# A change to a kernel

A Trainium2 kernel in raw Bass. Each change is traced through the code before it is run; then its result is given, and at the end why.

## The inputs

From the reference program:

~~~python
D_MODEL = 1024
BATCH = 1
SEQ = 1024
DEPTH = 2
DEC_BATCH = 8
DEC_SEQ = 8
PAST_LEN = 1024
PAGE_SIZE = 128
H_A = 4
DH_A = D_MODEL // 8
W_A = H_A * DH_A
CHUNK_A = 64
DH = 64
ROT_DIM = DH // 4
ROPE_THETA = 500000.0
BLK = 128
DIL_WINDOWS = (128, 512, 2048)
DIL_RATES = (1, 4, 16)
N_DIL = 3
H_B = D_MODEL // (2 * DH)
W_B = H_B * DH
H_C = D_MODEL // DH
KV_C = 2
WIN_C = 128
D_FF = 4 * D_MODEL
N_AB = (DEPTH + 1) // 2
N_C = DEPTH // 2
ALPHA = (2.0 * DEPTH) ** 0.25
BETA = (8.0 * DEPTH) ** -0.25
LN_EPS = 1e-5
IN_AB = 4 * W_A + 2 * H_A + 3 * N_DIL * W_B
OUT_AB = W_A + W_B
IN_C = (H_C + 2 * KV_C) * DH
OUT_C = H_C * DH
kernel_name = 'hybrid_mlstm_dilated_swa_decoder_step'
_drawn_inputs = setup_inputs
def setup_inputs(seed: int = 0) -> dict:
    key = jax.random.key(seed)
    ks = jax.random.split(key, 24)
    def nrm(k, shape, scale):
        return jax.random.normal(k, shape, jnp.float32) * scale
    b_gate = jnp.concatenate([nrm(ks[10], (N_AB, H_A), 0.1),
                              jnp.linspace(3.0, 6.0, H_A, dtype=jnp.float32)[None, :] + nrm(ks[11], (N_AB, H_A), 0.1)], axis=-1)
    return {
        'x_prompt': nrm(ks[0], (BATCH, SEQ, D_MODEL), 1.0),
        'x_sample': nrm(ks[1], (DEC_BATCH, DEC_SEQ, D_MODEL), 1.0),
        'state_mlstm_C': nrm(ks[2], (N_AB, DEC_BATCH, H_A, DH_A, DH_A), DH_A ** -0.5),
        'state_mlstm_n': nrm(ks[3], (N_AB, DEC_BATCH, H_A, DH_A), 0.5),
        'state_mlstm_m': nrm(ks[4], (N_AB, DEC_BATCH, H_A), 1.0),
        'cache_dil1_kv': nrm(ks[5], (N_AB, DEC_BATCH, min(DIL_WINDOWS[0], PAST_LEN), 2, H_B, DH), 1.0),
        'cache_dil2_kv': nrm(ks[6], (N_AB, DEC_BATCH, min(DIL_WINDOWS[1], PAST_LEN), 2, H_B, DH), 1.0),
        'cache_dil3_kv': nrm(ks[7], (N_AB, DEC_BATCH, min(DIL_WINDOWS[2], PAST_LEN), 2, H_B, DH), 1.0),
        'cache_swa_kv': nrm(ks[8], (N_C, DEC_BATCH, min(WIN_C, PAST_LEN), 2, KV_C, DH), 1.0),
        'w_in_ab': nrm(ks[9], (N_AB, D_MODEL, IN_AB), D_MODEL ** -0.5),
        'b_gate_ab': b_gate,
        'w_out_ab': nrm(ks[12], (N_AB, OUT_AB, D_MODEL), BETA * OUT_AB ** -0.5),
        'w_in_c': nrm(ks[13], (N_C, D_MODEL, IN_C), D_MODEL ** -0.5),
        'sinks_c': nrm(ks[14], (N_C, H_C), 0.5),
        'w_out_c': nrm(ks[15], (N_C, OUT_C, D_MODEL), BETA * OUT_C ** -0.5),
        'ln1_g': 1.0 + nrm(ks[16], (DEPTH, D_MODEL), 0.05),
        'ln1_b': nrm(ks[17], (DEPTH, D_MODEL), 0.02),
        'ln2_g': 1.0 + nrm(ks[18], (DEPTH, D_MODEL), 0.05),
        'ln2_b': nrm(ks[19], (DEPTH, D_MODEL), 0.02),
        'w_up': nrm(ks[20], (DEPTH, D_MODEL, D_FF), D_MODEL ** -0.5),
        'w_down': nrm(ks[21], (DEPTH, D_FF, D_MODEL), BETA * D_FF ** -0.5),
    }
def setup_inputs(seed=0):
    import zlib
    import numpy as np
    out = dict(_drawn_inputs(seed))
    spreads = {}
    factors = {'sinks_c': 8.0}
    for name, (base, spread) in spreads.items():
        noise = np.random.default_rng([zlib.crc32(name.encode()), seed]).standard_normal(out[name].shape)
        drawn = base * np.exp(spread * noise) if base else spread * noise
        out[name] = __import__('jax').numpy.asarray(drawn.astype(out[name].dtype))
    for name, factor in factors.items():
        out[name] = (out[name] * factor).astype(out[name].dtype)
    return out
~~~

## The kernel

This version passes the check below. Parts that the changes do not touch are left out, as marked.

~~~python
# ... lines 1 to 3 stand in the diff
from concourse import mybir
F32 = mybir.dt.float32
F32R = mybir.dt.float32r
ALU = mybir.AluOpType
ACT = mybir.ActivationFunctionType
AX = mybir.AxisListType
P = 128
D = 1024
KT = D // P
SEQ = 1024
NT = SEQ // P
BD, TD = 8, 8
NS = BD * TD
PAST = 1024
HA, DA = 4, 128
WA = HA * DA
HB, DH = 8, 64
WB = HB * DH
NG = 3
# ... lines 23 to 35 left out
def constants():
# ... lines 37 to 83 left out
    at, cols = {}, 0
    for name, a in c.items():
        at[name] = (cols, a.shape[1])
# ... lines 87 to 92 left out
    def __init__(self, sem, per=1, credit=0, pre=0):
        self.sem, self.per, self.credit, self.pre = sem, per, credit, pre
# ... lines 95 to 98 left out
class Phase:
    def __init__(self, nc, env):
        self.nc, self.env, self.stack, self.given = nc, env, ExitStack(), []
    def enter_context(self, manager):
        self.given.append(self.stack.enter_context(manager))
        return self.given[-1]
# ... lines 105 to 140 left out
        self.full_sem, self.free_sem, self.at, used = [], [], {}, {}
# ... lines 142 to 157 left out
        b, before = self.at[key]
        return self.full_sem[b], before + 1
    def free(self, *key):
        b, before = self.at[key]
        return self.free_sem[b], before + 1
    def empty(self, *key):
        b, before = self.at[key]
        return self.free_sem[b], before
@own_semaphores
def attention(nc, env, name, groups, cfg):
    H, QW, KW, swa = cfg["heads"], cfg["qw"], cfg["kw"], cfg["sinks"] is not None
    CHUNKS, SLOTS = cfg["chunks"], cfg["slots"]
    ZW = sum(w for w, _ in CHUNKS)
    COL = [sum(w for w, _ in CHUNKS[:c]) for c in range(len(CHUNKS))]
    NCH = len(CHUNKS)
# ... lines 173 to 177 left out
    TILES = NT + 1
    N = TILES * len(groups)
    HALVES = H // 8
    tiled = cfg["x_tiles"] is not None
# ... lines 182 to 197 left out
    def uses():
        for n in range(-2, N):
# ... lines 200 to 227 left out
            if attends(n):
                for b in range(HALVES):
# ... lines 230 to 241 stand in the diff
        rt_loaded = sem("rt_loaded")
        o_stored = [sem(f"o_stored{i}") for i in range(2)]
        kv_stored = [sem(f"kv_stored{i}") for i in range(6)]
        s_stored, sink_loaded = sem("s_stored"), sem("sink_loaded")
        x_hi, x_lo, w_hi, w_lo = sem("x_hi"), sem("x_lo"), sem("w_hi"), sem("w_lo")
        max_ready, exp_done, roped = (sem(nm) for nm in ("max_ready", "exp_done", "roped"))
# ... lines 248 to 273 stand in the diff
            if swa:
                own = prob[:, :, :].rearrange("p h k -> p (h k)").rearrange("p (k n) -> p k n", k=KT)
                return (*cfg["slots"], own)[c]
# ... lines 277 to 285 stand in the diff
            return src[:, halves_of_k[half], :] if tiled else src
        def x_count(n):
            return sum(16 for m in range(n % 2, n + 1, 2) if m >= given)
        def kv_parts(n):
            i, keep = n % TILES, group(n)["kv_tiles"]
# ... lines 291 to 296 left out
        with nc.Block() as block:
            @block.sync
            def _(sp):
                def load_x(n):
                    i = n % TILES
                    if tiled:
                        sp.dma_start(xn[n % 2][:, :], cfg["x_tiles"][n // TILES, i]).then_inc(x_loaded[n % 2], 16)
                        return
# ... lines 305 to 314 stand in the diff
                    g, i = group(n), n % TILES
# ... lines 316 to 319 left out
                def store_o(n):
                    g, i = group(n), n % TILES
# ... lines 322 to 328 left out
                if swa:
                    sp.dma_start(sinkb[:, :], cfg["sinks"].to_broadcast([P, H])).then_inc(sink_loaded, 16)
                if swa:
                    for ready in cfg["x_stored"]:
                        sp.wait_ge(*ready)
# ... lines 334 to 348 stand in the diff
                    if attends(n - 1):
                        for b in range(HALVES):
                            sp.wait_ge(*banks.free(n - 1, "o" if swa else "back", b))
                        store_o(n - 1)
                    if (n + 1) % TILES == NT and n + 2 < N:
                        sp.wait_ge(*lo_count((n + 2) // TILES, 0, 1))
                        cfg["load_chunk"](sp, (n + 2) // TILES, 2, staged((n + 2) // TILES, 2))
# ... lines 356 to 370 left out
                    if follow and n == 2:
                        for c in range(2):
                            sp.wait_ge(*lo_count(0, c, 1))
                        for u in range(4):
                            follow["load_w"](sp, u)
                    if n + 1 < N:
# ... lines 377 to 382 left out
                        if i == 1 and g + 1 < len(groups):
                            load_rope(g + 1)
                            for c in range(2):
                                sp.wait_ge(*lo_count(g, 1 + c, 1))
                                cfg["load_chunk"](sp, g + 1, c, staged(g + 1, c))
                        if i == 1 and g + 1 == len(groups) and cfg["prefetch"]:
                            for c in range(NCH):
                                sp.wait_ge(*lo_count(g, c, 1))
# ... lines 391 to 403 left out
            def _(pe):
# ... lines 405 to 442 left out
                        transposes([oT[0][:, 4 * b + u, :] for u in range(4)], P, n, "back", b)
# ... lines 444 to 459 stand in the diff
                            passes = sample_passes(xT[n % 2][0][:, k, :], hi, lo, k == KT - 1)
                        for q, (xp, wp, w) in enumerate(passes):
                            last = pe.matmul(bank(n, "z", c)[0:w, 0:CHUNKS[c][0]], xp, wp,
# ... lines 463 to 519 left out
            def _(act):
                def evacuate(dst, cols, *key):
                    act.wait_ge(*banks.full(*key))
                    nc.scalar.copy(dst, bank(*key)[:, 0:cols]).then_inc(banks.free(*key)[0], 1)
                def x_out(n):
                    rows = rows_of(n)
                    if tiled:
                        act.wait_ge(x_loaded[n % 2], x_count(n))
                        if n >= 2:
                            act.wait_ge(*banks.full(n - 2, "z", NCH - 1))
                    for half in range(2):
                        if not tiled:
                            act.wait_ge(*banks.full(n, "x", half))
                        nc.scalar.copy(xT[n % 2][0][:, halves_of_k[half], 0:rows], raw_x(n, half)[:, :, 0:rows]).then_inc(x_hi, 1)
                def round_weights(g, c):
                    act.wait_ge(cfg["w_sems"][g][c], 16)
# ... lines 536 to 542 stand in the diff
                        if h % 4 == 0:
                            act.wait_ge(max_ready, index(n) * (H // 4) + h // 4 + 1)
                        e = nc.scalar.activation(prob[:, h, 0:w], prob[:, h, 0:w], ACT.Exp, bias=nmx[:, h:h + 1], scale=SCALE,
                                                 accum_out=o[:, MX + H + h:MX + H + h + 1])
                        if h % 2 and not swa:
                            e.then_inc(exp_done, 1)
# ... lines 549 to 556 stand in the diff
                        x_out(1)
                for n in range(-1, N):
                    if attends(n):
                        exponentials(n)
                    if n + 1 < N and (n + 1) % TILES == NT and n + 2 < N:
                        for c in range(2):
                            round_weights((n + 2) // TILES, c)
# ... lines 564 to 567 left out
                    if follow and n == NT - 1:
                        act.wait_ge(*banks.full(NT, "z", NCH - 1))
# ... lines 570 to 587 left out
            def _(dve):
# ... lines 589 to 591 left out
                    ins.then_inc(dve_step, 1)
                    dve.wait_ge(dve_step, steps[0])
# ... lines 594 to 608 stand in the diff
                    dve.wait_ge(*banks.full(n, "z", c))
                    at = 0
                    for kind, a, w in CHUNKS[c][1]:
# ... lines 612 to 614 left out
                        if n >= back and not attends(n - back):
                            dve.wait_ge(s_stored, 32 * ((n - back) // TILES + 1))
# ... lines 617 to 646 left out
                def maxima(n, part):
                    w, o = P * spans(n), osb[index(n) % 2]
                    mask = cst(group(n)["mask"])[:, 2 * P - w:2 * P]
                    if swa and n == 0 and part == 0:
                        dve.wait_ge(*lo_count(0, 2, 1))
# ... lines 652 to 683 left out
                def scale_probs(n, part):
                    w, o, hs = P * spans(n), osb[n % 2], slice(8 * part, 8 * part + 8)
# ... lines 686 to 688 left out
                    dve.tensor_tensor(prob[:, hs, 0:w], prob[:, hs, 0:w],
                                      rden[:, hs].rearrange("p (h o) -> p h o", o=1).broadcast_to([P, 8, w]), ALU.mult).then_inc(scaled, 1)
# ... lines 691 to 698 stand in the diff
                        maxima(n, 0)
                    if attends(n - 1) and not swa:
                        o_out(n - 1)
                    if n >= 0 and n % TILES == NT and n + 1 < N:
                        rest_of_weights((n + 1) // TILES, 2)
# ... lines 704 to 737 left out
def mlstm(nc, env, cfg):
    EDGES = cfg["edges"]
    NCH, U = len(EDGES) - 1, 4
    KINDS = (("q", 0, WA), ("k", WA, 2 * WA), ("v", 2 * WA, 3 * WA), ("o", 3 * WA, 4 * WA), ("gate", 4 * WA, 4 * WA + 2 * HA))
    Q_T, K_T, G_T, C_T = 0, 1, 2, 3
    w_sems, cst = cfg["w_sems"], env["cst"]
# ... lines 744 to 748 left out
    with ExitStack() as ctx:
        def sb(nm, shape, dt=F32):
            return ctx.enter_context(nc.sbuf_tensor(f"m_{nm}", shape, dt))
        def sem(nm):
            return env["sems"].enter_context(nc.semaphore(f"m_{nm}"))
        xn = [sb(f"xn{i}", [P, D]) for i in range(2)]
# ... lines 755 to 769 left out
        cols = sb("cols", [P, P])
# ... lines 771 to 773 left out
        kw = sb("kw", [P, HA, P])
# ... lines 775 to 781 left out
        W_AT = [EDGES[c + 1] - EDGES[c] for c in range(NCH)]
        late = ExitStack()
        def sb_late(nm, shape):
            return late.enter_context(nc.sbuf_tensor(f"m_{nm}", shape, F32))
# ... lines 786 to 802 left out
        with ExitStack() as first:
            w_raw = [first.enter_context(nc.sbuf_tensor(f"m_w{c}_raw", [P, KT, W_AT[c]], F32)) for c in range(3)] + cfg["raw"]
# ... lines 805 to 810 left out
        w_hi, w_lo, x_hi, x_lo = sem("w_hi"), sem("w_lo"), Count(sem("x_hi"), 2), Count(sem("x_lo"), 2)
        z_full, z_free = Count(sem("z_full"), NCH), Count(sem("z_free"), NCH, credit=2)
        abs_ready, log_ready, z_ready = (Count(sem(s)) for s in ("abs_ready", "log_ready", "z_ready"))
        rows_ready, d_full, s_full = (Count(sem(s)) for s in ("rows_ready", "d_full", "s_full"))
        cols_ready, masked, w_ready, sw_ready = (Count(sem(s)) for s in ("cols_ready", "masked", "w_ready", "sw_ready"))
# ... lines 816 to 821 stand in the diff
        loaded, m0_loaded, s_cleared = sem("s_loaded"), sem("s_m0_loaded"), sem("s_cleared")
# ... lines 823 to 828 left out
        def ps(nm):
            return ctx.enter_context(nc.psum_tensor(f"m_{nm}", [P, 512], F32))
# ... lines 831 to 842 left out
        def raw_x(par, half, rows=P):
# ... lines 844 to 850 left out
        halves_of_k = [slice(0, KT // 2), slice(KT // 2, KT)]
        with nc.Block() as block:
            @block.sync
            def _(sp):
                later_tiles = cfg["x"][1:NT + 1].rearrange("(i two) p c -> two i p c", two=2)
                def load(par, tile):
                    sp.dma_start(xn[par][:, :], tile).then_inc(x_loaded[par], 16)
                sp.dma_start(biasb[:, :], cfg["bias"].to_broadcast([P, 2 * HA])).then_inc(bias_loaded, 16)
                load(0, cfg["x"][0])
                for half, ks in enumerate(halves_of_k):
                    cfg["load_first"](sp, ks, w_raw[0][:, ks, :], first_half if half == 0 else w_sems[0])
# ... lines 862 to 870 left out
                def load_state():
                    sp.wait_ge(z_full.sem, z_full.done(NT, NCH - 1))
# ... lines 873 to 879 stand in the diff
                        load(par ^ 1, later_tiles[par, i + 1])
                    elif par == 1:
# ... lines 882 to 884 left out
                sp.wait_ge(x_lo.sem, x_lo.done(0, 1))
# ... lines 886 to 914 left out
            def _(pe):
                def project(n, par, chunks):
                    for c in chunks:
                        pe.wait_ge(z_free.sem, z_free.done(n, c, back=2))
                        for k in range(KT):
                            if isinstance(n, int) and n == 0 and k % (KT // 2) == 0:
                                pe.wait_ge(w_lo, 2 * c + k // (KT // 2) + 1)
                            hi, lo = w_high[c][:, k, :], w_low[c][:, k, :]
# ... lines 923 to 930 left out
                def sample_transposes():
                    pe.wait_ge(z_free.sem, z_free.done(NT, NCH - 1))
# ... lines 933 to 1037 left out
            def _(act):
# ... lines 1039 to 1041 left out
                def x_out(i, par, rows=P):
                    act.wait_ge(x_loaded[par], 16 * (i + 1))
                    for half in range(2):
                        nc.scalar.copy(xT_hi[par][:, 4 * half:4 * half + 4, 0:rows], raw_x(par, half, rows)).then_inc(x_hi.sem, 1)
                def round_weights(c):
                    for half, ks in enumerate(halves_of_k):
                        act.wait_ge(first_half if c == half == 0 else w_sems[c], 16)
                        nc.scalar.copy(w_high[c][:, ks, :], w_raw[c][:, ks, :]).then_inc(w_hi, 1)
# ... lines 1050 to 1061 left out
                def step(i, par, n):
# ... lines 1063 to 1066 left out
                    nc.scalar.copy(frow[:, :], tbank(par, G_T)[32:32 + HA, 0:P]).then_inc(t_free.sem, 1)
# ... lines 1068 to 1071 left out
                    nc.scalar.copy(cols[:, :], tbank(par, C_T)[:, 0:P]).then_inc(t_free.sem, 1)
# ... lines 1073 to 1085 left out
                    nc.scalar.copy(num_in[:, HA - 1, :], wide(ps_o, 1, HA - 1)).then_inc(num_copied.sem, 1)
# ... lines 1087 to 1108 left out
                nc.scalar.copy(s_cols[:, :], ps_t[1][:, 0:P]).then_inc(cols_out, 1)
# ... lines 1110 to 1116 left out
                for hh in range(2):
                    mine = slice(hh * NS, (hh + 1) * NS)
# ... lines 1119 to 1124 stand in the diff
                nc.scalar.copy(nout[:, :], ps_d[0:BD * HA, 0:P]).then_inc(nT_out, 1)
            @block.gpsimd
            def _(pool):
# ... lines 1128 to 1147 left out
                pool.wait_ge(z_full.sem, z_full.done(NT, NCH - 1))
# ... lines 1149 to 1154 left out
                pool.memset(qz[:, :, :, :], 0.0).then_inc(s_cleared, 1)
                pool.wait_ge(s_cleared, 1)
# ... lines 1157 to 1162 stand in the diff
                def link(ins):
                    steps[0] += 1
# ... lines 1165 to 1170 left out
                def z_out(n, par, chunks):
                    for c in chunks:
                        dve.wait_ge(z_full.sem, z_full.done(n, c))
                        src, lo = zbank(par, c), EDGES[c]
                        sample = isinstance(n, int) and n == NT
                        held = NS if sample else P
                        for kind, a, b in KINDS:
# ... lines 1178 to 1183 left out
                            elif kind == "v":
                                heads = slice((a - V0) // DA, (b - V0) // DA)
# ... lines 1186 to 1206 left out
                def x_rest(n, par, sample=False):
                    for half in range(2):
                        ks = slice(4 * half, 4 * half + 4)
                        dve.wait_ge(x_hi.sem, x_hi.done(n, half))
                        held = NS if sample else P
                        dst = xT_hi[par][:, ks, NS:2 * NS] if sample else xT_lo[par][:, ks, :]
                        dve.tensor_tensor(dst, raw_x(par, half, held), xT_hi[par][:, ks, 0:held].bitcast(F32), ALU.subtract).then_inc(x_lo.sem, 1)
                def rest_of_weights(c):
                    for half, ks in enumerate(halves_of_k):
                        dve.wait_ge(w_hi, 2 * c + half + 1)
                        dve.tensor_tensor(w_low[c][:, ks, :], w_raw[c][:, ks, :], w_high[c][:, ks, :].bitcast(F32), ALU.subtract).then_inc(w_lo, 1)
                def gates(n, par):
                    dve.wait_ge(z_free.sem, z_free.done(n, NCH - 1))
# ... lines 1220 to 1379 left out
    for half in range(2):
# ... lines 1381 to 1402 left out
def window_sample_and_projection(nc, env, cfg, prior_psum, prior):
# ... lines 1404 to 1431 left out
    with ExitStack() as ctx:
        def sb(nm, shape, dt=F32):
            return ctx.enter_context(nc.sbuf_tensor(f"wp_{nm}", shape, dt))
        def sem(nm):
            return env["sems"].enter_context(nc.semaphore(f"wp_{nm}"))
# ... lines 1437 to 1453 left out
        mT = [[sb(f"mT{i}_{x}", [P, KT, P], F32R) for x in ("hi", "lo")] for i in range(2)]
        wo = [sb(f"wo_{x}", [P, KT, D], F32R) for x in ("hi", "lo")]
# ... lines 1456 to 1478 left out
        ob_stored, m_hi, m_lo, w_hi, w_lo = (sem(x) for x in ("ob_stored", "m_hi", "m_lo", "w_hi", "w_lo"))
# ... lines 1480 to 1484 left out
        def ahead(n):
            return n - (NTT - X_AHEAD)
        def staged(u):
            return (mlp_tiles["unit3"][:, :] if u == 3 else W[:, u * 2048:(u + 1) * 2048]).rearrange("p (k n) -> p k n", n=512)
# ... lines 1489 to 1502 left out
        def rest_of_weights(dve, u):
            dve.wait_ge(w_hi, u + 1)
            dve.tensor_tensor(w_unit(wo[1], u), staged(u), w_unit(wo[0], u).bitcast(F32), ALU.subtract).then_inc(w_lo, 1)
# ... lines 1506 to 1525 left out
                def load_x(n):
                    sp.dma_start(acc[n][0:rows_of(n), :], cfg["x"][n * P:n * P + rows_of(n), :]).then_inc(x_loaded[n % 2], 16)
# ... lines 1528 to 1542 left out
                        cfg["prefetch"](mlp_tiles)(sp)
# ... lines 1544 to 1789 left out
        return dict(load_w=load_w, load_mix=load_mix, load_samples=load_samples, weights=weights, rest_of_weights=rest_of_weights,
                    mix_out=mix_out, mix_rest=mix_rest, emit=emit)
@own_semaphores
def sample_and_projection(nc, env, cfg):
# ... lines 1794 to 1796 left out
    BLOCKS = ((0,), (1, 2, 3, 4), (5, 6, 7, 8))
    COL = {0: 8, 1: 0, 2: 1, 3: 2, 4: 3, 5: 4, 6: 5, 7: 6, 8: 7}
# ... lines 1799 to 1821 left out
    with ExitStack() as ctx:
        def sb(nm, shape, dt=F32):
            return ctx.enter_context(nc.sbuf_tensor(f"sp_{nm}", shape, dt))
        def ps(nm):
            return ctx.enter_context(nc.psum_tensor(f"sp_{nm}", [P, 512], F32))
        def sem(nm):
            return env["sems"].enter_context(nc.semaphore(f"sp_{nm}"))
# ... lines 1829 to 1856 left out
        mT = [sb(f"mT_{x}", [P, KT, P], F32R) for x in ("hi", "lo")]
        wo = [sb(f"wo_{x}", [P, KT, D], F32R) for x in ("hi", "lo")]
# ... lines 1859 to 1871 left out
        w_hi, w_lo, q_ready, max_ready, e_done, m_hi = (
            sem(nm) for nm in ("w_hi", "w_lo", "q_ready", "max_ready", "e_done", "m_hi"))
# ... lines 1874 to 1881 left out
        with nc.Block() as block:
# ... lines 1883 to 1901 left out
                def load_x(n):
                    src = cfg["x"][n * P:(n + 1) * P, :] if n < NT else cfg["xs"]
                    sp.dma_start(xt[0:rows_of(n), :], src).then_inc(x_loaded, 16)
# ... lines 1905 to 1971 left out
            def _(pe):
# ... lines 1973 to 1999 left out
                def project(n, c):
# ... lines 2001 to 2003 left out
                    for c in (c,):
# ... lines 2005 to 2008 left out
                        for k in range(KT):
                            hi, low = (w[:, k, c * 512:(c + 1) * 512] for w in wo)
# ... lines 2011 to 2094 left out
                act.wait_ge(cfg["w_sem"], 16)
# ... lines 2096 to 2136 left out
            def _(dve):
# ... lines 2138 to 2189 left out
                def mix_rest(n):
                    rows = rows_of(n)
                    for half in range(2):
                        dve.wait_ge(m_hi, 2 * n + half + 1)
                        ks = slice(4 * half, 4 * half + 4)
# ... lines 2195 to 2209 left out
                def rest_of_weights(c):
                    cs = slice(c * 512, (c + 1) * 512)
                    dve.wait_ge(w_hi, c + 1)
                    dve.tensor_tensor(wo[1][:, :, cs], cfg["w"][:, :, cs], wo[0][:, :, cs].bitcast(F32), ALU.subtract).then_inc(w_lo, 1)
# ... lines 2214 to 2221 left out
                for n in range(NTT + 2):
# ... lines 2223 to 2254 left out
                    if n == NTT:
                        ff["x_rest"](dve, 3)
# ... lines 2257 to 2260 left out
            ff["emit"](block)
NTOK = SEQ + NS
# ... lines 2263 to 2268 stand in the diff
FT = FG // P
X_AHEAD = 4
def mlp_tensors(nc, name, sb_of, order):
    shapes = {"acc8": ([P, D], F32), "eps": ([P, 1], F32), "stage": ([P, 4 * D], F32), "unit3": ([P, 2 * D], F32)}
    for x in ("hi", "lo"):
        shapes[f"up_{x}"], shapes[f"dn_{x}"] = ([P, KT, FG], F32R), ([P, FT, D], F32R)
        for c, (_, w) in enumerate(TOK_CHUNKS):
# ... lines 2276 to 2284 left out
    return {nm: sb_of.enter_context(nc.sbuf_tensor(f"{name}_{nm}", *shapes[nm]))
            for key in order for nm in (small if key == "small" else [key])}
def mlp(nc, env, name, cfg, tiles):
# ... lines 2288 to 2293 left out
    def sem(nm):
        return env["sems"].enter_context(nc.semaphore(f"{name}_{nm}"))
    up_flat, dn_flat_raw = cfg["up_raw"], cfg["dn_raw"]
    up_raw, dn_raw = up_flat.rearrange("p (k n) -> p k n", n=FG), dn_flat_raw.rearrange("p (f n) -> p f n", f=FT)
    up, dn = ([tiles[f"{w}_{x}"] for x in ("hi", "lo")] for w in ("up", "dn"))
    xT = [[tiles[f"xT{c}_{x}"] for x in ("hi", "lo")] for c in range(len(TOK_CHUNKS))]
    acc = cfg["acc"] + ([tiles["acc8"][:, :]] if len(cfg["acc"]) == NT else [])
    hT = [[tiles[f"hT{i}_{x}"] for x in ("hi", "lo")] for i in range(2)]
# ... lines 2302 to 2309 left out
    ahead = cfg["ahead"]
# ... lines 2311 to 2313 left out
    def load_x(sp, n):
        sp.dma_start(acc[n][0:rows_of(n), :], cfg["x"][n * P:n * P + rows_of(n), :]).then_inc(x_loaded[n], 16)
# ... lines 2316 to 2339 left out
        for half in range(2):
# ... lines 2341 to 2346 left out
    def x_out(act, n):
        for half in range(2):
            act.wait_ge(t_full, 2 * n + half + 1)
            nc.scalar.copy(x_part(0, half, n), ps_d[2 * (n % 2) + half][:, :].rearrange("p (k t) -> p k t", t=P)[:, :, 0:rows_of(n)])\
                .then_inc(t_free, 1)
    def x_rest(dve, n):
        for half in range(2):
            dve.wait_ge(t_free, 2 * n + half + 1)
            dve.tensor_tensor(x_part(1, half, n), ps_d[2 * (n % 2) + half][:, :].rearrange("p (k t) -> p k t", t=P)[:, :, 0:rows_of(n)],
                              as32(x_part(0, half, n)), ALU.subtract).then_inc(x_split, 1)
# ... lines 2357 to 2369 left out
    def emit(block):
# ... lines 2371 to 2398 left out
        def _(pe):
            def hidden_unit(n, b):
                f, (t0, w) = unit(b)
                pe.wait_ge(relu_done.sem, relu_done.done(n, b, back=3))
                x_hi, x_lo = xT[b // FT]
# ... lines 2404 to 2412 left out
            def down_part(n, par, b, weights, starts, stops):
                m, c = ORDER[b // 2], b % 2
                bank = ps_d[(n % 2 * DN + b) % 4 if isinstance(n, int) else (par * DN + b) % 4]
                for f in range(FT):
                    hi, lo = (w[:, f * D + c * 512:f * D + (c + 1) * 512] for w in weights)
# ... lines 2418 to 2546 left out
        def _(dve):
# ... lines 2548 to 2620 left out
            dve.tensor_tensor(last_dn[1], last_dn_raw, as32(last_dn[0]), ALU.subtract).then_inc(last_lo, 1)
# ... lines 2622 to 2632 left out
    return dict(load_x=load_x, x_transposes=x_transposes, x_out=x_out, x_rest=x_rest, first_up_high=first_up_high, first_up_low=first_up_low, emit=emit)
def program(nc, a, o):
    with ExitStack() as ctx:
        def dram(nm, shape):
            return nc.dram_tensor(nm, shape, F32, kind="Internal").ap()
        def sem(nm):
            return ctx.enter_context(nc.semaphore(nm))
        consts = ctx.enter_context(nc.sbuf_tensor("consts", [P, RESIDENT], F32))
        front = ctx.enter_context(ExitStack())
        m_edges = (0, 3 * P, 6 * P, 10 * P, 13 * P, 4 * WA + 2 * HA)
        with ExitStack() as early:
            m_raw = [early.enter_context(nc.sbuf_tensor(f"m_w{c}_raw", [P, KT, m_edges[c + 1] - m_edges[c]], F32)) for c in (3, 4)]
        with ExitStack() as early:
# ... lines 2646 to 2651 stand in the diff
        og = [dram(f"og{g}", (SEQ, SROW)) for g in range(NG)]
        zs = dram("zs", (NS, 3 * NG * WB))
        mix = dram("mix", (SEQ + NS, D))
# ... lines 2655 to 2660 left out
        w_sems = {}
        def load_chunk(eng, dst, c, name, ranges, src):
            if name not in w_sems:
                w_sems[name] = [sem(f"w_{name}{i}") for i in range(len(ranges))]
            c0, width = ranges[c]
            eng.dma_start(dst, src.rearrange("(k p) n -> p k n", p=P)[:, :, c0:c0 + width]).then_inc(w_sems[name][c], 16)
        def load_staged(eng, slots, chunks, name, ranges, src):
            for c in chunks:
                load_chunk(eng, slots[:, :, c % 2 * 512:c % 2 * 512 + ranges[c][1]], c, name, ranges, src)
        def load_group(eng, g, chunks):
            load_staged(eng, w_group, chunks, f"g{g}", group_ranges(g), w_in)
        def load_m(eng, c, dst):
            load_chunk(eng, dst, c, "m", m_ranges, w_in)
        def load_m_first(eng, ks, dst, loaded):
            c0, width = m_ranges[0]
# ... lines 2676 to 2681 stand in the diff
        w_sems["m"] = [sem(f"w_m{c}") for c in range(len(m_ranges))]
        mlstm(nc, env, dict(
# ... lines 2684 to 2691 stand in the diff
            out_rows = out_p.rearrange("s two h d -> s two (h d)")
            def kv_rows(i, par, which):
# ... lines 2694 to 2714 left out
            return dict(rate=rate, mask="m_pair" if rate == 16 else "m_dil", rope=a["rope"][g], out=og[g], kv_tiles=("last", "odd", "all")[g],
                        kv_rows=kv_rows, spread=spread, store_sample=store_sample, copy_sample=copy_sample)
        wo_sem0 = sem("wo_loaded0")
# ... lines 2718 to 2724 stand in the diff
        zs_c = dram("zs_c", (NS, (HC + 2 * KVC) * DH))
        mixT_c = dram("mixT_c", (NT, P, D))
        mix_c = dram("mix_c", (NS, D))
# ... lines 2728 to 2745 left out
        def windowed():
# ... lines 2747 to 2759 left out
            attention(nc, env, "c", [dict(
                rate=1, mask="m_swa", rope=a["rope"][0], out=mixT_c, kv_tiles="last",
                kv_rows=lambda i, par, which: [out_p[:, which, :]], spread=spread, store_sample=store_sample, copy_sample=copy_sample)],
                dict(heads=HC, qw=HC * DH, kw=KVC * DH, sinks=a["sinks_c"][0:1, :], x_tiles=None, x=x_mid[1][0:SEQ, :],
                     xs=x_mid[1][SEQ:SEQ + NS, :], w_sems=[w_sems["c"]], out_norm=True, x_given=[w_group[:, n, :] for n in range(2)],
                     chunks=[(2 * KVC * DH, [("qk", HC * DH, KVC * DH), ("v", 0, KVC * DH)]), (512, [("qk", 0, 512)]), (512, [("qk", 512, 512)])],
                     slots=c_slots, prefetch=None, follow=projection, x_stored=[(f_sems[0][2], 16 * 5), (f_sems[0][3], 16 * 4)],
                     load_chunk=lambda sp, g, c, dst: load_chunk(sp, dst, c, "c", c_ranges, a["w_in_c"][0])))
        c_ranges = [(HC * DH, 2 * KVC * DH), (0, 512), (512, 512)]
        w_sems["c"] = [sem(f"w_c{c}") for c in range(len(c_ranges))]
# ... lines 2770 to 2774 left out
        sample_and_projection(nc, env, dict(
# ... lines 2776 to 2779 left out
            caches=[a[f"cache_dil{g + 1}_kv"][0] for g in range(NG)], zs=zs, mix=mix, og=og, w=w_group, w_sem=wo_sem0, x=xp, xs=xs,
            out=x_mid[0], g=a["ln1_g"][0:1, :], b=a["ln1_b"][0:1, :]))
        key_stack.close()
        def second_mlp(tiles, psum, x_ready, bank2_free):
            return feed_forward(1, tiles, acc=[w_group[:, n, :] for n in range(NT)], up_raw=tiles["stage"][:, 0:2 * D],
                                dn_raw=tiles["stage"][:, 2 * D:4 * D], psum=psum, ahead=X_AHEAD, x_ready=x_ready, bank2_free=bank2_free,
                                prefetch=lambda sp: None)
# ... lines 2787 to 2832 left out
~~~

## The check

Each version is built for the chip and then run in the instruction-level simulator with its race detector on. The run must end, and the outputs must be finite and agree with the reference within bounds. A version can fail by a data race, a semaphore race, a deadlock, NaN or inf, wrong values, a read of memory that it has not written, or a refusal by the build. The simulator fills memory that was never written with NaN and refuses most reads of bytes that still belong to an earlier tile. The race detector takes semaphore waits and drains, with what follows from them, as order. Queue order serves between TensorE's matmuls and transposes, except in the row-tile case below; on another engine it does not order a compute instruction's write after an earlier compute instruction's read, whatever the distance. It also counts as data races, when nothing orders them, two engines on one PSUM bank and 32-partition quadrant, reads included; two matmuls from different row tiles of one tiling mode into one bank and quadrant; and two Pool instructions in which different Q7 cores both read or both write the same 16 partitions, the cores being counted from each operand's start partition. A wait on an engine's compute instruction covers its earlier compute instructions. Most reads of SBUF or PSUM bytes last written under another tensor's name are refused, padding included.

## Change 1, to the kernel above

~~~diff
--- before.py
+++ after.py
@@ -1,3 +1,4 @@
+import math
 from contextlib import ExitStack
 import numpy as np
 import concourse.bass as bass
@@ -230,12 +231,15 @@
                     yield (n, "o", b), "c"
     with ExitStack() as ctx:
         def sb(nm, shape, dt=F32):
+            taken[0] += 4 * math.prod(shape[1:])
             return ctx.enter_context(nc.sbuf_tensor(f"{name}_{nm}", shape, dt))
         def ps(nm):
             return ctx.enter_context(nc.psum_tensor(f"{name}_{nm}", [P, 512], F32))
         def sem(nm):
             return env["sems"].enter_context(nc.semaphore(f"{name}_{nm}"))
-        given = len(cfg["x_given"])
+        taken = [0]
+        given_first = 1 if tiled else 0
+        given = given_first or len(cfg["x_given"])
         psum = [ps(f"ps_{'aaaabbcc'[b]}{b}") for b in range(8)]
         banks = Banks(sem, {"a": 4, "b": 2, "c": 2}, uses())
         x_loaded = [sem(f"x_loaded{i}") for i in range(2)]
@@ -248,26 +252,41 @@
         sk_ready, sink_done, dve_step, scaled = sem("sk_ready"), sem("sink_done"), sem("dve_step"), sem("scaled")
         follow = cfg["follow"](psum, banks) if cfg["follow"] else None
         xT = [[sb(f"xT{i}_{x}", [P, KT, P], F32R) for x in ("hi", "lo")] for i in range(2)]
+        if tiled:
+            xn = [sb(f"xn{i}", [P, D])[:, :] for i in range(2)]
         prob = sb("prob", [P, H, 2 * P])
         qk = [sb(f"qk{i}", [P, QW + KX]) for i in range(2)]
         v = [sb(f"v{i}", [P, KW]) for i in range(3)]
         kT = [sb(f"kT{i}", [P, UT, P]) for i in range(2)]
         if swa:
             sb("gap", [P, 97])
-        w_parts = [sb(f"w_{x}", [P, KT, ZW], F32R) for x in ("hi", "lo")]
+        w_all = [sb(f"w_{x}", [P, KT, ZW - given_first * CHUNKS[0][0]], F32R) for x in ("hi", "lo")]
         halves_of_k = [slice(0, KT // 2), slice(KT // 2, KT)]
         pT = sb("pT", [P, 2 * H, P])
         oT = [sb(f"oT{i}", [P, PAIRS, P]) for i in range(2 if swa else 1)]
         MX = 0 if swa else H * DH
         osb = [sb(f"o{i}", [P, MX + 2 * H]) for i in range(2)]
         qT = sb("qT", [P, QT, P])
-        xn = [t[:, :] for t in cfg["x_given"]] or [sb(f"xn{i}", [P, D])[:, :] for i in range(2)]
+        if not tiled:
+            xn = [t[:, :] for t in cfg["x_given"]]
         rt = [sb(f"rt{i}", [P, NT, 32]) for i in range(min(2, len(groups)))]
         rt_s = sb("rt_s", [P, 32])
         nmx = sb("nmx", [P, H])
         rot = sb("rot", [P, 2 * NROPE * 16])
         if swa:
             sinkb, sink8, sk, rden = (sb(nm, [P, H]) for nm in ("sinkb", "sink8", "sk", "rden"))
+        if tiled:
+            sb("gap", [P, (FIRST_PARTS - taken[0]) // 4])
+            for x in ("hi", "lo"):
+                sb(f"w0_{x}", [P, KT, CHUNKS[0][0]], F32R)
+            xT[0], w_first = cfg["ahead"]["x"], cfg["ahead"]["w"]
+        def w_part(x, c):
+            if given_first and c == 0:
+                return w_first[x]
+            at = COL[c] - given_first * CHUNKS[0][0]
+            return w_all[x][:, :, at:at + CHUNKS[c][0]]
+        def made(g, c):
+            return given_first and g == 0 and c == 0
         def bank(*key):
             return psum[banks.at[key][0]]
         def staged(g, c):
@@ -277,9 +296,9 @@
             at = SLOTS[(g * NCH + c) % len(SLOTS)]
             return cfg["w"][:, :, at:at + CHUNKS[c][0]]
         def hi_count(g, c, half):
-            return 2 * (g * NCH + c) + half + 1
+            return 2 * (g * NCH + c - given_first) + half + 1
         def lo_count(g, c, half):
-            return w_lo, 2 * (NCH * g + c) + half + 1
+            return w_lo, 2 * (NCH * g + c - given_first) + half + 1
         def raw_x(n, half):
             src = xn[n % 2] if tiled else bank(n, "x", half)
             src = src.rearrange("p (k t) -> p k t", t=P)
@@ -305,10 +324,10 @@
                     src = cfg["x"][i * P:(i + 1) * P, :] if i < NT else cfg["xs"]
                     sp.dma_start(xn[n % 2][0:rows_of(n), :], src).then_inc(x_loaded[n % 2], 16)
                 def x_used(n):
-                    if tiled:
-                        sp.wait_ge(x_lo, 2 * n + 2)
-                    else:
+                    if not tiled:
                         sp.wait_ge(*banks.full(n, "x", 1))
+                    elif n >= given_first:
+                        sp.wait_ge(x_lo, 2 * (n - given_first) + 2)
                 def load_rope(g):
                     sp.dma_start(rt[g % 2][:, :, :], groups[g]["rope"].rearrange("n p c -> p n c")).then_inc(rt_loaded, 16)
                 def store_kv(n):
@@ -334,15 +353,12 @@
                     for c in (1, 2):
                         cfg["load_chunk"](sp, 0, c, staged(0, c))
                 else:
-                    load_x(0)
+                    cfg["load_chunk"](sp, 0, 2, staged(0, 2))
                 load_rope(0)
                 sp.dma_start(rt_s[0:NS, :], cst("rope_s", DRAM=True)[0:NS, :]).then_inc(rt_loaded, 16)
                 if not swa:
                     load_x(1)
                 env["sems"].clear_spent(sp)
-                if not swa:
-                    sp.wait_ge(*lo_count(0, 0, 1))
-                    cfg["load_chunk"](sp, 0, 2, staged(0, 2))
                 x_used(0)
                 load_x(2)
                 for n in range(-1, N):
@@ -444,16 +460,15 @@
                 def project(n, c):
                     rows = rows_of(n)
                     if c == 0:
-                        if tiled:
-                            pe.wait_ge(x_lo, 2 * n + 2)
+                        if tiled and n >= given_first:
+                            pe.wait_ge(x_lo, 2 * (n - given_first) + 2)
                         for half in () if tiled else range(2):
                             pe.wait_ge(*banks.free(n, "x", half))
                     begin(n, "z", c)
-                    cols = slice(COL[c], COL[c] + CHUNKS[c][0])
                     for k in range(KT):
-                        if n % TILES == 0 and k % (KT // 2) == 0:
+                        if n % TILES == 0 and k % (KT // 2) == 0 and not made(n // TILES, c):
                             pe.wait_ge(*lo_count(n // TILES, c, k // (KT // 2)))
-                        hi, lo = (w[:, k, cols] for w in w_parts)
+                        hi, lo = (w_part(x, c)[:, k, :] for x in range(2))
                         if rows == P:
                             passes = [(*xw, P) for xw in split_passes((xT[n % 2][0][:, k, :], hi), (xT[n % 2][1][:, k, :], lo))]
                         else:
@@ -536,7 +551,7 @@
                     if g:
                         act.wait_ge(*banks.full(g * TILES - 1, "z", c))
                     for ks in halves_of_k:
-                        nc.scalar.copy(w_parts[0][:, ks, COL[c]:COL[c] + CHUNKS[c][0]], staged(g, c)[:, ks, :]).then_inc(w_hi, 1)
+                        nc.scalar.copy(w_part(0, c)[:, ks, :], staged(g, c)[:, ks, :]).then_inc(w_hi, 1)
                 def exponentials(n):
                     w, o = P * spans(n), osb[index(n) % 2]
                     for h in range(H):
@@ -549,8 +564,9 @@
                         if swa and h % 8 == 7:
                             act.wait_ge(sk_ready, 2 * n + h // 8 + 1)
                             nc.scalar.activation(sk[:, h - 7:h + 1], sk[:, h - 7:h + 1], ACT.Exp).then_inc(sink_done, 1)
-                round_weights(0, 0)
-                x_out(0)
+                if not tiled:
+                    round_weights(0, 0)
+                    x_out(0)
                 for c in range(1, NCH):
                     round_weights(0, c)
                     if swa and c == 1:
@@ -594,15 +610,14 @@
                 def x_rest(n):
                     rows = rows_of(n)
                     for half, ks in enumerate(halves_of_k):
-                        dve.wait_ge(x_hi, 2 * n + half + 1)
+                        dve.wait_ge(x_hi, 2 * (n - given_first) + half + 1)
                         dst = xT[n % 2][1][:, ks, :] if rows == P else xT[n % 2][0][:, ks, NS:2 * NS]
                         last = dve.tensor_tensor(dst, raw_x(n, half)[:, :, 0:rows], xT[n % 2][0][:, ks, 0:rows].bitcast(F32), ALU.subtract)
                         last.then_inc(x_lo if tiled else banks.free(n, "x", half)[0], 1)
                 def rest_of_weights(g, c):
-                    cols = slice(COL[c], COL[c] + CHUNKS[c][0])
                     for half, ks in enumerate(halves_of_k):
                         dve.wait_ge(w_hi, hi_count(g, c, half))
-                        dve.tensor_tensor(w_parts[1][:, ks, cols], staged(g, c)[:, ks, :], w_parts[0][:, ks, cols].bitcast(F32),
+                        dve.tensor_tensor(w_part(1, c)[:, ks, :], staged(g, c)[:, ks, :], w_part(0, c)[:, ks, :].bitcast(F32),
                                           ALU.subtract).then_inc(w_lo, 1)
                 def z_out(n, c):
                     rows = rows_of(n)
@@ -691,8 +706,9 @@
                 if swa:
                     dve.wait_ge(sink_loaded, 16)
                     dve.tensor_scalar(sink8[:, :], sinkb[:, :], 1.0 / SCALE, None, ALU.mult)
-                rest_of_weights(0, 0)
-                x_rest(0)
+                if not tiled:
+                    rest_of_weights(0, 0)
+                    x_rest(0)
                 rest_of_weights(0, 1)
                 for n in range(-1, N):
                     if attends(n):
@@ -816,6 +832,8 @@
         kw_ready, sig_ready, all_full, num_copied = (Count(sem(s)) for s in ("kw_ready", "sig_ready", "all_full", "num_copied"))
         ga_ready = Count(sem("ga_ready"))
         first_half = sem("first_half")
+        next_x, next_hi = sem("next_x"), sem("next_hi")
+        ahead = cfg["ahead"]
         state_ready = Count(sem("state_ready"), 1, credit=1)
         exp_gate = Count(sem("exp_gate"))
         dve_step = sem("dve_step")
@@ -873,7 +891,7 @@
                     for k in range(4):
                         sp.dma_start(C0[:, 2 * k:2 * k + 2, :, :].rearrange("p b h e -> p (b h) e"),
                                      cfg["C0"][2 * k:2 * k + 2].rearrange("b h d e -> d (b h) e")).then_inc(loaded, 16)
-                    cfg["prefetch"](sp)
+                    cfg["prefetch"](sp, next_x)
                 def step(i, par, n, more):
                     if more:
                         sp.wait_ge(x_lo.sem, x_lo.done(n + 1, 1))
@@ -1119,6 +1137,11 @@
                     nc.scalar.activation(ecol_2[mine, 0:2], s_cols[mine, 96 + hh:96 + HA:2], ACT.Exp)
                     last = nc.scalar.activation(ecol_2[mine, 2:4], s_cols[mine, 64 + hh:64 + HA:2], ACT.Exp, scale=-1.0)
                 last.then_inc(ecol_out, 1)
+                act.wait_ge(ahead["w_sem"], 16)
+                for ks in halves_of_k:
+                    nc.scalar.copy(ahead["w"][0][:, ks, :], ahead["w_raw"][:, ks, :]).then_inc(next_hi, 1)
+                act.wait_ge(next_x, 16)
+                nc.scalar.copy(ahead["x"][0][:, :, :].rearrange("p k t -> p (k t)"), ahead["x_raw"][:, :]).then_inc(next_hi, 1)
                 act.wait_ge(nq_full, 1)
                 nc.scalar.copy(s_num_in[:, :, :].rearrange("p u e -> p (u e)"), ps_o[:, 0:2 * P]).then_inc(num_out, 1)
                 act.wait_ge(nT_full, 1)
@@ -1157,6 +1180,12 @@
                 pool.wait_ge(ecol_out, 1)
                 pool.tensor_tensor(s_kw[:, :, :], z[0][0:NS, WA:2 * WA].rearrange("p (h d) -> p h d", d=P),
                                    ecol_k[:, :].rearrange("p (h o) -> p h o", o=1).broadcast_to([NS, HA, P]), ALU.mult).then_inc(kw_out, 1)
+                for half, ks in enumerate(halves_of_k):
+                    pool.wait_ge(next_hi, half + 1)
+                    pool.tensor_tensor(ahead["w"][1][:, ks, :], ahead["w_raw"][:, ks, :], ahead["w"][0][:, ks, :].bitcast(F32), ALU.subtract)
+                pool.wait_ge(next_hi, 3)
+                pool.tensor_tensor(ahead["x"][1][:, :, :].rearrange("p k t -> p (k t)"), ahead["x_raw"][:, :],
+                                  ahead["x"][0][:, :, :].rearrange("p k t -> p (k t)").bitcast(F32), ALU.subtract)
             @block.vector
             def _(dve):
                 steps, base, s_steps = [0], [0], [0]
@@ -2263,6 +2292,7 @@
 NPAD = (NT + 1) * P
 ORDER = (0, 1, NT) + tuple(range(2, NT))
 EARLY = 4
+FIRST_PARTS = 135 * 1024
 TOK_CHUNKS = [(0, 384), (384, 384), (768, 320)]
 FG = 256
 NFG = FF // FG
@@ -2646,6 +2676,14 @@
             m_low = [early.enter_context(nc.sbuf_tensor(f"m_w{c}_lo", [P, KT, m_edges[c + 1] - m_edges[c]], F32R)) for c in (3, 4)]
             m_xT_lo = early.enter_context(nc.sbuf_tensor("m_xT1_lo", [P, KT, P], F32R))
         w_group = front.enter_context(nc.sbuf_tensor("w_group", [P, KT, 2 * WB], F32))
+        with ExitStack() as early:
+            g_x = [early.enter_context(nc.sbuf_tensor(f"g_first_x_{x}", [P, KT, P], F32R)) for x in ("hi", "lo")]
+            for x in ("hi", "lo"):
+                early.enter_context(nc.sbuf_tensor(f"g_second_x_{x}", [P, KT, P], F32R))
+            g_x_raw = early.enter_context(nc.sbuf_tensor("g_first_x", [P, D], F32))
+        with ExitStack() as early:
+            early.enter_context(nc.sbuf_tensor("g_in_front", [P, FIRST_PARTS // 4], F32))
+            g_w0 = [early.enter_context(nc.sbuf_tensor(f"g_first_w_{x}", [P, KT, WB], F32R)) for x in ("hi", "lo")]
         def cst(nm, DRAM=False):
             c0, w = CONST_AT[nm]
             return (a["const"] if DRAM else consts)[:, c0:c0 + w]
@@ -2676,6 +2714,10 @@
             eng.dma_start(dst, w_in.rearrange("(k p) n -> p k n", p=P)[:, ks, c0:c0 + width]).then_inc(loaded, 16)
         def group_ranges(g):
             return [(QB0 + j * NG * WB + g * WB, WB) for j in range(3)]
+        def prefetch_first(sp, x_sem):
+            load_group(sp, 0, (0,))
+            sp.dma_start(g_x_raw[:, :], a["xT"][0, 0]).then_inc(x_sem, 16)
+            load_group(sp, 0, (1,))
         m_ranges = [(a, b - a) for a, b in zip(m_edges, m_edges[1:])]
         for g in range(NG):
             w_sems[f"g{g}"] = [sem(f"w_g{g}_{c}") for c in range(3)]
@@ -2684,8 +2726,9 @@
             x=a["xT"][0], raw=m_raw, low=m_low, xT_lo=m_xT_lo, edges=m_edges, w_sems=w_sems["m"], bias=a["b_gate_ab"][0:1, :], out=mix,
             C_p=o[2][0, 0], C_s=o[3][0], n_p=o[4][0, 0], n_s=o[5][0], m_p=o[6][0, 0], m_s=o[7][0],
             C0=a["state_mlstm_C"][0], n0=a["state_mlstm_n"][0], m0=a["state_mlstm_m"][0],
+            ahead=dict(x=g_x, x_raw=g_x_raw, w=g_w0, w_raw=w_group[:, :, 0:WB], w_sem=w_sems["g0"][0]),
             load_consts=lambda sp: sp.dma_start(consts[:, :], a["const"][:, 0:RESIDENT]).then_inc(const_loaded, 16),
-            load_weights=load_m, load_first=load_m_first, prefetch=lambda sp: load_group(sp, 0, (0, 1))))
+            load_weights=load_m, load_first=load_m_first, prefetch=prefetch_first))
         def dilated(g):
             cache_in, out_p, out_s = a[f"cache_dil{g + 1}_kv"][0], o[8 + 2 * g][0, 0], o[9 + 2 * g][0]
             keep, rate = KEEP_P[g], RATES[g]
@@ -2718,7 +2761,7 @@
         def prefetch_wo0(sp):
             sp.dma_start(w_group[:, :, :], a["w_out_ab"][0].rearrange("(k p) n -> p k n", p=P)).then_inc(wo_sem0, 16)
         attention(nc, env, "g", [dilated(g) for g in range(NG)], dict(
-            heads=HB, qw=WB, kw=WB, sinks=None, x_tiles=a["xT"], w=w_group, w_sems=[w_sems[f"g{g}"] for g in range(NG)], out_norm=False,
+            heads=HB, qw=WB, kw=WB, sinks=None, x_tiles=a["xT"], ahead=dict(x=g_x, w=g_w0), w=w_group, w_sems=[w_sems[f"g{g}"] for g in range(NG)], out_norm=False,
             chunks=[(WB, [("qk", 0, WB)]), (WB, [("qk", WB, WB)]), (WB, [("v", 0, WB)])], slots=[0, 512], x_given=(), prefetch=prefetch_wo0, follow=None,
             load_chunk=lambda sp, g, c, dst: load_chunk(sp, dst, c, f"g{g}", group_ranges(g), w_in)))
         x_mid = [dram(f"x_mid{i}", (SEQ + NS, D)) for i in range(2)]
~~~

### Trace

1. Hunks in order.
   - An `import math`.
   - `sb` in `attention` counts bytes in `taken`, and `given_first` is 1 for the tiled call.
   - `xn` moves up behind `xT`. `w_parts` becomes `w_all` without chunk 0. A gap and two `w0_*` tensors end the layout, and `xT[0]` and `w_first` come from `cfg["ahead"]`.
   - `hi_count`, `lo_count`, `x_used`, the PE wait and the `x_rest` wait shift by `given_first`.
   - SP loads group 0 chunk 2 at once instead of x tile 0. ACT and DVE drop chunk 0 and tile 0.
   - `mlstm` gains `next_x` and `next_hi`, three ACT copies and three Pool subtractions. Its prefetch also loads x tile 0.
   - `program` adds `g_first_x_*`, `g_first_x` and `g_first_w_*`.

2. Layout in `attention`, tiled. `xT` is four tensors of 4096 B, then two `xn` of 4096 B. From the end of `w_group`, `xn0` stands at 16384. In `program`, after `w_group`, come `g_first_x_hi` at 0, `_lo` at 4096, two second tensors up to 16384, and `g_first_x` at 16384. So `g_first_x` shares bytes with `xn0` and the x parts share with the placeholders `xT0_*`. No other attention tensor covers `xT[0]`, provided nothing left out sits between the two allocations.

3. Does `w0` land at the same place? `w_all` is 8 * 1024 * 4 = 32768 B each. The gap is `(FIRST_PARTS - taken[0]) // 4`, so `w0_hi` starts at 138240 with the widths taken below, if the gap is not negative. Taking KX = 512, four-unit `kT` and `qT`, and NROPE = 16, the sum is 24576 + 8192 + 8192 + 6144 + 4096 + 65536 + 8192 + 2048 + 4224 + 2048 + 2048 + 128 + 32 + 2048 = 137504. The gap is then 736 B. Those widths are assumed, but the constant sits just above the sum. The growth over the old layout is 736 B. The total with `consts` cannot be formed, since RESIDENT is left out.

4. Reads under another name? PE reads `xT[0]` and `w_first` through `g_first_*`, and in `mlstm` ACT and Pool write through the same tensors. From tile 2 on, ACT writes `xT[0][0]` and DVE writes `xT[0][1]`, the same handles again. `xn0` is first filled under `g_xn0` by `load_x(2)` before `x_out(2)` reads it. `ahead["w_raw"]` is a slice of `w_group`, filled by `load_group` as `w_group`. All names match.

5. The x counts. ACT's first `x_out` is now tile 1, which brings `x_hi` to 2. DVE waits 2 * (1 - 1) + half + 1 = 1, 2 and brings `x_lo` to 2. PE for n = 1 waits 2, for n = 2 it waits 4, and for n = 26 it waits 52 out of 26 * 2 = 52. Tile 0 has no wait. `x_count(2)` skips m = 0 and gives 16; `load_x(2)` is the first increment of `x_loaded[0]`. `x_count(1)` is 16. These agree.

6. The weight counts. `round_weights(0, 1)` makes `w_hi` 1, 2, and `hi_count(0, 1, half)` = 1, 2. Chunk 2 gives 3, 4. Group 1 chunk 0 gives 2 * (3 - 1) + 1 = 5. The last, g = 2 and c = 2, gives 15, 16. `lo_count` follows suit. PE skips only (0, 0) through `made`. SP's wait `lo_count(0, 0, 1)`, which would have become zero too, is removed. In the SWA call `given_first` is 0 and `given` stays 2.

7. Is chunk 2 loaded over live data? Its slot is SLOTS[2 % 2] = 0, the old chunk 0 staging. Its readers are ACT and Pool at the end of `mlstm`. The removed wait had guarded this; now the boundary between the blocks has to. Pool's last subtraction carries no increment, and PE reads its result with no wait. The earlier version's `load_x(0)` and `xT` writes likewise reused `mlstm` bytes with no visible wait, which leans on an engine-wide boundary. The exit code of `Block` and lines 1381 to 1402 are not printed, so this rests on that boundary rather than on a printed line.

8. The slots later. Group 1 chunk 0 goes to 512 after `lo_count(0, 1, 1)`, and chunk 1 to slot 0 after `lo_count(0, 2, 1)`. Each wait names the previous user of its slot. No overlap.

9. The `mlstm` handoff. SP first waits `z_full.done(NT, NCH - 1)`, then loads chunk 0 on `w_sems["g0"][0]`, x on `next_x` and chunk 1 on its own semaphore. ACT waits 16 on the chunk 0 semaphore, copies two halves (`next_hi` 1, 2), waits `next_x` 16 and copies x (`next_hi` 3). Pool waits 1, 2, 3. Each DMA has its own semaphore, so no other completion can meet a wait. The Trainium skill on DMA says only the full 16 means that all data landed; both waits use it.

10. Which old bytes do these writes meet? `m_xn0` and `m_xn1` are the first tensors of `mlstm` and lie under the x parts. Their last readers are the `x_out` and `x_rest` of tiles 8 and 7, whose results PE consumed before the last `z_full`. ACT reaches its copies after the sample chain and Pool after waiting that same `z_full`. Under `g_first_x` lie tensors from lines 755 to 769, left out. Under 138240 to 171008 lie tensors that are left out too (w parts). Whether a late sample tensor lives there cannot be read from the page.

11. Deadlock? ACT now stops for two DMAs before `nq_full`. SP issues them after a projection already done, and nothing printed in `load_state` waits for a later ACT step. DVE and PE only get ACT's later increments later. No cycle shows.

12. Operands. Pool subtracts SBUF from SBUF with no PSUM operand, start partition 0 in every operand, so each core keeps its own partitions. The 64-partition `s_kw` also starts at 0. The F32R output with a bitcast F32 input has the form DVE used. The x shapes are both [128, 1024], and tile `a["xT"][0, 0]` is `x_tiles[0, 0]`.

13. Overwrites in attention. `x_out(2)` writes `xT[0]` after `banks.full(0, "z", 2)`. `round_weights(1, 0)` writes `w_first[0]` after `banks.full(8, "z", 0)`. `load_x(2)` overwrites `g_first_x` without a wait of its own, again across the boundary of step 7; ACT and Pool are its only readers.

14. Weighing. Counts, names, slots and shapes agree. What remains is placement: a late `mlstm` tensor under the 135 KiB mark or under `g_first_x` would give a race or a stale-owner read. The riskiest new access is ACT's write to `g_first_w_hi` inside `mlstm`; `act.wait_ge(ahead["w_sem"], 16)` orders its source and, through SP's `z_full` wait, follows the last projection. The forecast is a pass, with a data race next.

Verdict before the run: it passes the check (chance of passing: 77 in 100).

### Result

The version passed the check. It also gave the right result on a Trainium2 chip.

## Why change 1 passed

A near version read memory that it had not written, or went out of bounds:

~~~text
RuntimeError: Attempt to read data for sbuf tensor g_xT0_hi (id: 105) accessed memory that's potentially conflicting with
  - g_first_x_hi (line 2678, 
~~~

From that version to this one:

~~~diff
--- before.py
+++ after.py
@@ -278,5 +278,7 @@
         if tiled:
             sb("gap", [P, (FIRST_PARTS - taken[0]) // 4])
-            w_first = [sb(f"w0_{x}", [P, KT, CHUNKS[0][0]], F32R) for x in ("hi", "lo")]
+            for x in ("hi", "lo"):
+                sb(f"w0_{x}", [P, KT, CHUNKS[0][0]], F32R)
+            xT[0], w_first = cfg["ahead"]["x"], cfg["ahead"]["w"]
         def w_part(x, c):
             if given_first and c == 0:
@@ -2760,5 +2762,5 @@
             sp.dma_start(w_group[:, :, :], a["w_out_ab"][0].rearrange("(k p) n -> p k n", p=P)).then_inc(wo_sem0, 16)
         attention(nc, env, "g", [dilated(g) for g in range(NG)], dict(
-            heads=HB, qw=WB, kw=WB, sinks=None, x_tiles=a["xT"], w=w_group, w_sems=[w_sems[f"g{g}"] for g in range(NG)], out_norm=False,
+            heads=HB, qw=WB, kw=WB, sinks=None, x_tiles=a["xT"], ahead=dict(x=g_x, w=g_w0), w=w_group, w_sems=[w_sems[f"g{g}"] for g in range(NG)], out_norm=False,
             chunks=[(WB, [("qk", 0, WB)]), (WB, [("qk", WB, WB)]), (WB, [("v", 0, WB)])], slots=[0, 512], x_given=(), prefetch=prefetch_wo0, follow=None,
             load_chunk=lambda sp, g, c, dst: load_chunk(sp, dst, c, f"g{g}", group_ranges(g), w_in)))
~~~

The change makes `mlstm` prepare tile 0 and weight chunk 0 of the next phase. Attention then skips `x_out(0)`, `x_rest(0)` and chunk 0. So PE's first read in `project(0, 0)` takes bytes that only ACT and Pool wrote, as `g_first_x_hi`, `g_first_x_lo` and the `g_first_w_*` pair.

Equal addresses are not enough. The check states the deciding rule: most reads of SBUF or PSUM bytes last written under another tensor's name are refused. The line that satisfies it is `xT[0], w_first = cfg["ahead"]["x"], cfg["ahead"]["w"]`, together with `ahead=dict(x=g_x, w=g_w0)` in the attention call. The tensors `g_xT0_*` and `w0_*` then only hold the space.

The near version lacked both. Its `xT[0]` remained attention's own tensor, and its `w_first` was a new pair of `w0_*` tensors. The message names a read of `g_xT0_hi` over `g_first_x_hi`, likely PE's first matmul on tile 0. The weight pair had the same defect, but that was not run, since the x read stopped first.

The skipped work also shifts the counts. `2 * (n - given_first) + 2` gives 2 for tile 1, which is what DVE's two increments supply.

The trace in hindsight. Step 4 decided it, with step 2: the bytes are written and read through the same `g_first_*` handles. The sums recount to 137504, a 736 B gap, and 171008 as the end of `w0_lo`. Step 3 assumed its hidden widths, and the passing build supports only that the layout fits. Steps 7 and 13 rested on the unprinted boundary between the two blocks, and step 10 on left-out `mlstm` tensors. The race detector's pass settles those orders for the check. The correct result on the chip agrees but proves no order. Step 14 named the `w_sem` wait as the line for its riskiest access, while the near run points to the handle assignment that step 4 had already closed.

To carry over. When one phase prepares data that a later phase reads at the same SBUF address, check that the later phase reads through the tensor that was written and not through its own overlapping tensor. Then recount every wait whose first increments were skipped.
